# A change to a kernel

A Trainium2 kernel in raw Bass. Each change is traced through the code before it is run; then its result is given, and at the end why.

## The inputs

From the reference program:

~~~python
D_MODEL = 1024
BATCH = 1
SEQ = 512
DEPTH = 1
DEC_BATCH = 1
DEC_SEQ = 1024
PAST_LEN = 128
MIX_DIM = D_MODEL
POOL_WINDOWS = (2, 4, 8, 16)
N_POOL_GROUPS = len(POOL_WINDOWS)
POOL_DIM = MIX_DIM // 2
POOL_GROUP_DIM = POOL_DIM // N_POOL_GROUPS
N_HEADS = 8
QK_NOPE_DIM = 64
QK_ROPE_DIM = 32
V_HEAD_DIM = 64
ATTN_DIM = N_HEADS * V_HEAD_DIM
Q_LORA_RANK = 384
KV_LORA_RANK = 256
ROPE_THETA = 10000.0
Q_BLOCK = 128
IN_PROJ_DIM = POOL_DIM + Q_LORA_RANK + KV_LORA_RANK + QK_ROPE_DIM
N_EXPERTS = 16
CAPACITY_FACTOR = 2
FFN_HIDDEN = 512
LN_EPS = 1e-5
RMS_EPS = 1e-6
DEEPNORM_ALPHA = (2.0 * DEPTH) ** 0.25
DEEPNORM_BETA = (8.0 * DEPTH) ** -0.25
kernel_name = "hybrid_pool_mla_expert_choice_encoder"
_drawn_inputs = setup_inputs
def setup_inputs(seed: int = 0) -> dict:
    key = jax.random.key(seed)
    ks = jax.random.split(key, 24)
    f32 = jnp.float32
    L = DEPTH
    def nrm(k, shape, scale):
        return jax.random.normal(k, shape, f32) * scale
    return {
        "x_prompt": jax.random.normal(ks[0], (BATCH, SEQ, D_MODEL), f32),
        "x_sample": jax.random.normal(ks[1], (DEC_BATCH, DEC_SEQ, D_MODEL), f32),
        "ln_in_g": 1.0 + nrm(ks[2], (D_MODEL,), 0.02),
        "ln_in_b": nrm(ks[3], (D_MODEL,), 0.02),
        "w_in": nrm(ks[4], (L, D_MODEL, IN_PROJ_DIM), D_MODEL ** -0.5),
        "w_pool": nrm(ks[5], (L, N_POOL_GROUPS, POOL_GROUP_DIM, POOL_GROUP_DIM), POOL_GROUP_DIM ** -0.5),
        "pool_scale": 1.0 + nrm(ks[6], (L, POOL_DIM), 0.1),
        "q_norm_g": 1.0 + nrm(ks[7], (L, Q_LORA_RANK), 0.02),
        "w_uq": nrm(ks[8], (L, Q_LORA_RANK, N_HEADS * (QK_NOPE_DIM + QK_ROPE_DIM)), Q_LORA_RANK ** -0.5),
        "kv_norm_g": 1.0 + nrm(ks[9], (L, KV_LORA_RANK), 0.02),
        "w_ukv": nrm(ks[10], (L, KV_LORA_RANK, N_HEADS * (QK_NOPE_DIM + V_HEAD_DIM)), KV_LORA_RANK ** -0.5),
        "w_o": nrm(ks[11], (L, MIX_DIM, D_MODEL), MIX_DIM ** -0.5 * DEEPNORM_BETA),
        "ln1_g": 1.0 + nrm(ks[12], (L, D_MODEL), 0.02),
        "ln1_b": nrm(ks[13], (L, D_MODEL), 0.02),
        "w_router": nrm(ks[14], (L, D_MODEL, N_EXPERTS), D_MODEL ** -0.5),
        "w_gate": nrm(ks[15], (L, N_EXPERTS, D_MODEL, FFN_HIDDEN), D_MODEL ** -0.5),
        "w_up": nrm(ks[16], (L, N_EXPERTS, D_MODEL, FFN_HIDDEN), D_MODEL ** -0.5),
        "w_down": nrm(ks[17], (L, N_EXPERTS, FFN_HIDDEN, D_MODEL), FFN_HIDDEN ** -0.5 * DEEPNORM_BETA),
        "ln2_g": 1.0 + nrm(ks[18], (L, D_MODEL), 0.02),
        "ln2_b": nrm(ks[19], (L, D_MODEL), 0.02),
    }
def setup_inputs(seed=0):
    import zlib
    import numpy as np
    out = dict(_drawn_inputs(seed))
    spreads = {}
    factors = {'ln_in_b': 2.879,
     'q_norm_g': 8.0,
     'kv_norm_g': 8.0,
     'ln2_g': 24.351,
     'ln2_b': 23.88,
     'pool_scale': 4.472,
     'ln1_g': 2.677,
     'ln1_b': 3.73}
    for name, (base, spread) in spreads.items():
        noise = np.random.default_rng([zlib.crc32(name.encode()), seed]).standard_normal(out[name].shape)
        drawn = base * np.exp(spread * noise) if base else spread * noise
        out[name] = __import__('jax').numpy.asarray(drawn.astype(out[name].dtype))
    for name, factor in factors.items():
        out[name] = (out[name] * factor).astype(out[name].dtype)
    return out
~~~

## The kernel

This version passes the check below. Parts that the changes do not touch are left out, as marked.

~~~python
from contextlib import ExitStack
import concourse.bass as bass
from concourse import mybir
import numpy as np
F32, F32R, U32, I32 = mybir.dt.float32, mybir.dt.float32r, mybir.dt.uint32, mybir.dt.int32
ALU, ACT, AX = mybir.AluOpType, mybir.ActivationFunctionType, mybir.AxisListType
P = 128
D = 1024
S_SAMPLE, S_PROMPT = 1024, 512
T = S_SAMPLE + S_PROMPT
N_TILES = T // P
SAMPLE_TILES = S_SAMPLE // P
# ... lines 13 to 15 left out
QK = NOPE + ROPE
Q_RANK, KV_RANK = 384, 256
IN_DIM = POOL_DIM + Q_RANK + KV_RANK + ROPE
N_EXPERTS, FFN = 16, 512
# ... lines 20 to 23 left out
KD = D // P
# ... lines 25 to 38 left out
    for n, after in zip(numbers, numbers[1:] + [None]):
# ... lines 40 to 50 left out
def phase_project(nc, ident, dram, late, handed):
    with ExitStack() as ctx:
# ... lines 53 to 86 left out
        consts_loaded, ln_loaded = m.sem("a_consts_loaded"), m.sem("a_ln_loaded")
# ... lines 88 to 114 left out
        def _(sp):
# ... lines 116 to 144 left out
            def rows_of(t):
                name, t = ("x_sample", t) if t < SAMPLE_TILES else ("x_prompt", t - SAMPLE_TILES)
                return dram[name][t * P:(t + 1) * P, :]
# ... lines 148 to 240 left out
        def _(act):
# ... lines 242 to 256 left out
            def square(j, s):
                act.wait_ge(lat_done, 2 * (2 * j + s) + 1)
                act.wait_ge(sq_done, 2 * (2 * j + s))
                act.activation(squares[:, :], ps_lat[0][:, 0:Q_RANK], ACT.Square, scale=Q_RANK ** -0.5,
                               accum_out=mean_sq[:, s, 0:1]).then_inc(sq_done, 1)
                act.wait_ge(lat_done, 2 * (2 * j + s) + 2)
                act.wait_ge(sq_done, 2 * (2 * j + s) + 1)
                act.activation(squares[:, 0:KV_RANK], ps_lat[1][:, 0:KV_RANK], ACT.Square, scale=KV_RANK ** -0.5,
                               accum_out=mean_sq[:, s, 1:2]).then_inc(sq_done, 1)
# ... lines 266 to 270 left out
            def copy_latT(j, s):
# ... lines 272 to 278 left out
                act.activation(qT_hi[:, :, cols], qT[:, :, cols], ACT.Copy).then_inc(q_hi_done, 1)
            def copy_v(j, s, bank):
                act.wait_ge(v_done, 2 * j + s + 1)
                act.wait_ge(v_stored[s], 16 * j)
                act.activation(v_out[:, s, :, 0, :], bank[:, :].rearrange("p (h v) -> p h v", v=V_DIM), ACT.Copy).then_inc(v_hi_done, 1)
# ... lines 284 to 305 left out
            act.activation(handed.key_weights(w_hi), handed.wk_as_rows(), ACT.Copy).then_inc(handed.w_hi_done, 1)
            act.wait_ge(handed.wq_widened, 4)
            act.activation(handed.query_weights(w_hi), handed.wq_as_rows(), ACT.Copy).then_inc(handed.w_hi_done, 1)
# ... lines 309 to 315 left out
        def _(dve):
# ... lines 317 to 403 left out
            dve.wait_ge(ln_loaded, 16)
# ... lines 405 to 564 left out
def phase_attention(nc, ident, dram, late, handed):
    with ExitStack() as ctx:
# ... lines 567 to 598 left out
        neg_max = m.sb("neg_max", [P, 2, 2])
# ... lines 600 to 639 left out
        def _(sp):
            v_rows = dram["v"].rearrange("(t p) c -> p t c", p=P)
            def load_v(column, head):
                sp.dma_start(f32(v_parts[:, :, head, :, :].rearrange("p t a v -> p t (a v)")),
                             v_rows[:, :, bass.ds(column, 2 * V_DIM)]).then_inc(v_loaded[head], 16)
# ... lines 645 to 647 left out
            def load_rotary(head, cols, loaded):
                for part, to in (("hi", k_hi), ("lo", k_lo)):
                    sp.dma_start(f32(to[0:2 * ROPE, head, cols]), dram["krT_" + part][:, cols]).then_inc(loaded, 16)
# ... lines 651 to 673 left out
            def step(i, last=False):
                if last:
                    load_output_weights()
                if not last:
                    at = [sp.snap((i + 1) * 2 * size) for size in (QK, 1)]
# ... lines 679 to 742 left out
        def _(act):
            def round_key_weights(i):
                act.wait_ge(wk_loaded, 32 * (i + 1))
                act.wait_ge(k_done, 3 * i)
                act.activation(handed.key_weights(latent_hi), handed.wk_as_rows(), ACT.Copy).then_inc(w_hi_done, 1)
            def round_query_weights(i):
                act.wait_ge(wq_widened, 4 * (i + 1))
                act.wait_ge(q_done, BLOCKS * i)
                act.activation(handed.query_weights(latent_hi), handed.wq_as_rows(), ACT.Copy).then_inc(w_hi_done, 1)
            def round_q(i, b):
# ... lines 753 to 755 left out
                act.activation(q_hi[:, b % 2, :], q_work[:, :], ACT.Copy).then_inc(q_hi_done, 1)
            def round_probsT(i, n):
                unit = unit_of[n]
                for h in range(2):
                    act.wait_ge(o_done, UNITS * i + max(unit - 1, 0))
                    act.wait_ge(t_done, HALVES * i + 2 * n + h + 1)
                    act.activation(pT_hi[unit % 2][half_place(n, h)], ps_t[h][:, :].rearrange("p (k t) -> p k t", t=P),
                                   ACT.Copy).then_inc(t_hi_done, 1)
# ... lines 764 to 772 left out
            def copy_low(i, unit):
                act.wait_ge(o_done, UNITS * i + unit + 1)
                act.wait_ge(o_added, UNITS * i + max(unit - 1, 0))
                act.activation(o_low[:, unit % 2, :], ps_unit[unit][V_DIM:P, :], ACT.Copy).then_inc(o_low_copied, 1)
            def copy_inverses(i):
                act.wait_ge(inv_turned, i + 1)
                act.wait_ge(inv_stored, 16 * i)
                act.activation(inv_row[:, :], ps_q[inv_as_rows], ACT.Copy).then_inc(inv_copied, 1)
            def round_keys(i, blocks=range(3)):
                for blk in blocks:
                    act.wait_ge(k_done, 3 * i + blk + 1)
                    for head in range(2):
                        act.activation(k_hi[NOPE:P, head, blk * BLK:(blk + 1) * BLK],
                                       ps_k[blk][head * NOPE:(head + 1) * NOPE, :], ACT.Copy).then_inc(k_hi_done, 1)
# ... lines 787 to 819 left out
        def _(dve):
# ... lines 821 to 849 left out
            def rest_probsT(i, n):
# ... lines 851 to 855 left out
                for h in range(2):
                    dve.wait_ge(t_hi_done, HALVES * i + 2 * n + h + 1)
                    at = half_place(n, h)
                    nc.vector.tensor_tensor(pT_lo[unit % 2][at], ps_t[h][:, :].rearrange("p (k t) -> p k t", t=P),
                                            f32(pT_hi[unit % 2][at]), ALU.subtract).then_inc(t_lo_done, 1)
# ... lines 861 to 919 left out
        def _(pe):
# ... lines 921 to 990 left out
            def step(i, last=False):
# ... lines 992 to 1010 left out
                nc.tensor.transpose(ps_q[inv_as_rows], inv_sum[:, :, :].rearrange("p h t -> p (h t)"), ident[:, :]).then_inc(inv_turned, 1)
# ... lines 1012 to 1032 left out
class AttentionStart:
# ... lines 1034 to 1041 left out
    POOL_COLS, LATENT_COLS, REST_COLS = slice(0, 512), slice(512, 1024), slice(1024, 1024 + P)
    def queries(self, w, blk):
        return w[:, 3:6, self.POOL_COLS] if blk == 2 else w[:, 0:3, self.POOL_COLS if blk else self.LATENT_COLS]
    def keys(self, part, blk):
        if blk == 0:
            return self.first_keys[:, part * 1024:(part + 1) * 1024].rearrange("p (k t) -> p k t", k=KVT_)
        w = (self.w_hi, self.w_lo)[part]
# ... lines 1049 to 1063 left out
    def load_keys(self, sp, dram, blk):
        cols = slice(blk * 512, (blk + 1) * 512)
        for x, part in enumerate(("hi", "lo")):
            sp.dma_start(f32(self.keys(x, blk)), dram["kvT_" + part].rearrange("(k p) t -> p k t", p=P)[:, :, cols]).then_inc(self.kv_loaded[blk], 16)
    def load_queries(self, sp, dram, blk):
        cols = slice(blk * 512, (blk + 1) * 512)
        for part, w in (("hi", self.w_hi), ("lo", self.w_lo)):
            sp.dma_start(f32(self.queries(w, blk)), dram["qT_" + part].rearrange("(k p) t -> p k t", p=P)[:, :, cols]).then_inc(self.q_loaded[blk], 16)
    def load_weights(self, nc, sp, dram, q_column, head):
        w_q = dram["w_uq"].rearrange("(t p) (h c) -> p t (h c)", p=P, c=QK)
        w_k = dram["w_ukv"].rearrange("(t p) (h c) -> t p h c", p=P, c=NOPE + V_DIM)
        sp.dma_start(self.wq_raw[:, :, :, :].rearrange("p t h c -> p t (h c)"),
                     w_q[:, :, bass.ds(q_column, 2 * QK)]).then_inc(self.wq_loaded, 16)
        for k in range(KVT_):
            sp.dma_start(self.wk_raw[:, k, :, :], w_k[k][:, bass.ds(head, 2), 0:NOPE]).then_inc(self.wk_loaded, 16)
class ExpertWeights:
    CHUNK, HALF, N_CHUNKS = 2048, FFN // 2, 6
# ... lines 1081 to 1086 left out
        self.rows = [self.raw[t // 2][:, t % 2 * D:(t % 2 + 1) * D] for t in range(N_TILES)]
# ... lines 1088 to 1091 left out
    def load(self, sp, e, c):
        if c in self.DOWN:
            rows = slice((c - 4) * 2 * P, (c - 3) * 2 * P)
            src = self.dram["w_down"][bass.ds(e, 1), rows, :].rearrange("e (k p) d -> p (e k) d", p=P)
            dst = self.raw[c].rearrange("p (k d) -> p k d", d=D)
        else:
            w = self.dram["w_gate" if c in self.GATE else "w_up"]
            cols = slice(c // 2 * self.HALF, (c // 2 + 1) * self.HALF)
            src = w[bass.ds(e, 1), :, cols].rearrange("e (k p) f -> p (e k) f", p=P)
            dst = self.raw[c].rearrange("p (k f) -> p k f", f=self.HALF)
        sp.dma_start(dst, src).then_inc(self.loaded[c], 16)
def phase_mix(nc, ident, dram, route, experts, late, first_rows):
    with ExitStack() as ctx:
# ... lines 1105 to 1117 left out
        x1T = m.sb("x1T", [P, KD, P])
        GROUPS, STRIP = 4, 32
        w_router, add_groups = m.sb("w_router", [P, KD, STRIP]), m.sb("add_groups", [P, N_EXPERTS])
        logitsT, neg_max, e_logits = m.sb("logitsT", [P, P]), m.sb("router_neg_max", [P, 1]), m.sb("e_logits", [P, N_EXPERTS])
        e_sum, e_inv = m.sb("e_sum", [P, 1]), m.sb("e_inv", [P, 1])
        quarter = lambda x: slice(32 * x, 32 * x + N_EXPERTS)
        SAMPLE_LISTS, PROMPT_LISTS, ALL_LISTS = slice(0, 32 + N_EXPERTS), slice(64, 96 + N_EXPERTS), slice(0, 96 + N_EXPERTS)
        HALF_SAMPLE, HALF_PROMPT = S_SAMPLE // 2, S_PROMPT // 2
        affinity = m.sb("affinity", [P, ALL_LISTS.stop])
        affT = m.sb("affT_sample", [SAMPLE_LISTS.stop, HALF_SAMPLE])
        left = [m.sb(f"topk_left{s}", [ALL_LISTS.stop, HALF_SAMPLE]) for s in range(2)]
        value, index = m.sb("topk_value", [P, CAP_SAMPLE + CAP_PROMPT]), m.sb("topk_index", [P, CAP_SAMPLE + CAP_PROMPT], U32)
        lists = m.sb("topk_lists", [P, 2, P])
        turned_second = m.sb("topk_turned_second", [P, 2, 2, N_EXPERTS])
        first_wins, token_f = m.sb("topk_first_wins", [P, 2, N_EXPERTS]), m.sb("topk_token_f", [P, 2, N_EXPERTS])
        ps_mix = [m.ps(f"ps_mix{s}", (P, D)) for s in range(2)]
        ps_t = [m.ps(f"ps_x1T{s}") for s in range(2)]
        ps_r, ps_a = m.ps("ps_router"), m.ps("ps_affinity")
        consts_loaded, ln_loaded, filled = late.consts_loaded, m.sem("c_ln_loaded"), m.sem("c_filled")
# ... lines 1137 to 1146 left out
        wo_done, summed, stats_part, stats_done = m.sem("c_wo_done"), m.sem("c_summed"), m.sem("c_stats_part"), m.sem("c_stats_done")
        eps_added, rstd_done, centred, scaled, x1_done = (m.sem("c_" + x) for x in ("eps_added", "rstd_done", "centred", "scaled", "x1_done"))
        acc_done, groups_step = m.sem("c_acc_done"), m.sem("c_groups_step")
        x1_stored, acc_stored = [m.sem(f"c_x1_stored{s}") for s in range(2)], [m.sem(f"c_acc_stored{s}") for s in range(2)]
        t_done, t_copied, logits_done, logits_copied, logits_turned = (m.sem("c_" + x) for x in ("t_done", "t_copied", "logits_done", "logits_copied", "logits_turned"))
        r_max_done, r_exp_done, r_inv_done, r_aff_done, aff_turned, aff_copied = (
            m.sem("c_" + x) for x in ("r_max_done", "r_exp_done", "r_inv_done", "r_aff_done", "aff_turned", "aff_copied"))
        topk_step, lists_turned, lists_copied = m.sem("c_topk_step"), m.sem("c_lists_turned"), m.sem("c_lists_copied")
        values_listed = m.sem("c_values_listed")
# ... lines 1156 to 1162 stand in the diff
        def found_in(source, part):
            rows = quarter(part)
            got = source[rows, 0:CAP_SAMPLE] if part < 2 else source[rows, PROMPT_FIRST:PROMPT_FIRST + CAP_PROMPT]
            if part % 2:
                got = got[:, ::-1]
            return got if part < 2 else got.unsqueeze(1).to_broadcast([N_EXPERTS, 2, CAP_PROMPT])
        def list_row(x, part):
            to = lists[quarter(part), x, :]
            return to if part < 2 else to.rearrange("p (a c) -> p a c", a=2)
        block = ctx.enter_context(nc.Block())
        def steps(eng, step):
            for s in range(2):
                step(s)
            with eng.Fori(1, SAMPLE_TILES // 4 + 1) as i:
                for b in range(2):
                    step(2 * i + b, b)
            for s in range(SAMPLE_TILES // 2 + 2, N_TILES + 2):
                step(s)
        def has(s, lag):
            return not isinstance(s, int) or lag <= s < N_TILES + lag
        def rows_of(t):
            if not isinstance(t, int) or t < SAMPLE_TILES // 2:
                return quarter(0)
            return quarter(1 if t < SAMPLE_TILES else 2 if t < SAMPLE_TILES + 2 else 3)
        @block.sync
        def _(sp):
            def load_d(s, slot):
                sp.dma_start(d[slot], dram["dT"].rearrange("(k p) t -> p k t", p=P)[:, :, bass.ds(s * P, P)]).then_inc(d_loaded[slot], 16)
            def load_mix(s, slot):
                cols = bass.ds(s * P, P)
# ... lines 1193 to 1200 left out
            def load_x0(s, slot):
                sp.dma_start(x0[:, slot, :], dram["x0"][bass.ds(s * P, P), :]).then_inc(x0_loaded[slot], 16)
# ... lines 1203 to 1208 left out
            sp.dma_start(ln_g[:, :], dram["ln1_g"].partition_broadcast(P)).then_inc(ln_loaded, 16)
            sp.dma_start(ln_b[:, :], dram["ln1_b"].partition_broadcast(P)).then_inc(ln_loaded, 16)
            sp.wait_ge(filled, 7)
            sp.dma_start(w_router[:, :, 0:N_EXPERTS], dram["w_router"].rearrange("(k p) e -> p k e", p=P)).then_inc(ln_loaded, 16)
            load_x0(1, 1)
            def step(s, slot=None):
                slot = s % 2 if slot is None else slot
                if not isinstance(s, int) or s + 2 < N_TILES:
                    sp.wait_ge(mix_lo_done, s + 1)
                    sp.wait_ge(pool_done, s + 1)
                    if isinstance(s, int) and s + 2 == SAMPLE_TILES:
# ... lines 1220 to 1231 left out
                if has(s, 1):
                    t = s - 1
                    sp.wait_ge(x1_done, s)
                    sp.dma_start(dram["x1"][bass.ds(t * P, P), :], x1[:, 1 - slot, :]).then_inc(x1_stored[1 - slot], 16)
                    sp.wait_ge(acc_done, s)
                    sp.dma_start(dram["acc"][bass.ds(t * P, P), :], acc[:, 1 - slot, :]).then_inc(acc_stored[1 - slot], 16)
# ... lines 1238 to 1242 left out
        def _(pool):
# ... lines 1244 to 1246 left out
            pool.memset(affinity[:, :], 0.0).then_inc(filled, 1)
            pool.memset(left[(JOIN - 1) % 2][:, :], -1.0).then_inc(filled, 1)
            pool.memset(affT[:, :], -1.0).then_inc(filled, 1)
            pool.memset(lists[:, :, :], 0.0).then_inc(filled, 1)
            pool.memset(w_router[:, :, :], 0.0).then_inc(filled, 1)
            pool.wait_ge(filled, 7)
            strips = ident[:, :].rearrange("p (g c) -> p c g", g=GROUPS)[:, 0:N_EXPERTS, :]
            pool.tensor_tensor(add_groups[:, :], strips[:, :, 0], strips[:, :, 1], ALU.add).then_inc(groups_step, 1)
            for g in range(2, GROUPS):
                pool.wait_ge(groups_step, g - 1)
                pool.tensor_tensor(add_groups[:, :], add_groups[:, :], strips[:, :, g], ALU.add).then_inc(groups_step, 1)
            pool.wait_ge(ln_loaded, 48)
            def step(s, slot=None):
                slot = s % 2 if slot is None else slot
                if not has(s, 0):
# ... lines 1262 to 1276 left out
            for q, (rows, source) in enumerate(zip(first_rows.into, first_rows.sources(dram))):
                pool.wait_ge(lists_copied, q + 2)
                pool.indirect_dma_start(rows, None, source,
                                        bass.IndirectOffsetOnAxis(ap=route["rows"][q][:, 0:1], axis=0)).then_inc(first_rows.gathered[q], 16)
        @block.scalar
        def _(act):
            def round_attention(s, slot):
                act.wait_ge(mix_scaled, s + 1)
                if not isinstance(s, int) or s >= 2:
                    act.wait_ge(wo_done, s - 1)
                act.activation(mix_hi[:, slot, 4:8, :], mix_raw[:, slot, :, :], ACT.Copy).then_inc(mix_hi_done, 1)
            def round_pool(s, slot):
                act.wait_ge(pool_done, s + 1)
                act.activation(mix_hi[:, slot, 0:4, :], ps_t[0][:, :].rearrange("p (k t) -> p k t", t=P), ACT.Copy).then_inc(pool_hi_done, 1)
            for k in range(KD):
                act.wait_ge(w_loaded[k], 16)
                act.activation(w_hi[k], w_raw[k], ACT.Copy).then_inc(w_hi_done, 1)
                if k == 0:
                    round_pool(0, 0)
                elif k == 3:
                    round_attention(0, 0)
            def split_expert(c):
                act.wait_ge(wo_done, N_TILES)
                act.wait_ge(experts.loaded[c], 16)
# ... lines 1301 to 1313 stand in the diff
                if has(s, -1) and not (isinstance(s, int) and s + 1 >= N_TILES):
                    round_attention(s + 1, 1 - slot)
                    round_pool(s + 1, 1 - slot)
                if has(s, 1):
                    if not isinstance(s, int) or s >= 3:
# ... lines 1319 to 1328 stand in the diff
                            act.wait_ge(logits_done, s - 1)
# ... lines 1330 to 1335 stand in the diff
            act.wait_ge(topk_step, TOPK_STEPS - 4 - 1)
            for part in range(4):
                act.activation(list_row(1, part), found_in(value, part), ACT.Copy).then_inc(values_listed, 1)
        @block.vector
        def _(dve):
            def scale_attention(s, slot):
# ... lines 1342 to 1344 left out
            def rest_attention(s, slot):
                dve.wait_ge(mix_hi_done, s + 1)
                nc.vector.tensor_tensor(mix_lo[:, slot, 4:8, :], mix_raw[:, slot, :, :], f32(mix_hi[:, slot, 4:8, :]),
                                        ALU.subtract).then_inc(mix_lo_done, 1)
            def rest_pool(s, slot):
                dve.wait_ge(pool_hi_done, s + 1)
                nc.vector.tensor_tensor(mix_lo[:, slot, 0:4, :], ps_t[0][:, :].rearrange("p (k t) -> p k t", t=P),
                                        f32(mix_hi[:, slot, 0:4, :]), ALU.subtract).then_inc(pool_lo_done, 1)
            nc.vector.tensor_reduce(second_half[:, :], ident[:, CAP_PROMPT:2 * CAP_PROMPT], op=ALU.add, axis=AX.X).then_inc(half_known, 1)
            dve.wait_ge(consts_loaded, 32)
            nc.vector.tensor_tensor(w_pool, w_pool, pool_scale, ALU.mult).then_inc(wp_scaled, 1)
            for k in range(KD):
                dve.wait_ge(w_hi_done, k + 1)
                nc.vector.tensor_tensor(w_lo[k], w_raw[k], f32(w_hi[k]), ALU.subtract).then_inc(w_lo_done, 1)
                if k == 0:
                    rest_pool(0, 0)
                elif k == 3:
                    scale_attention(0, 0)
                    rest_attention(0, 0)
            scale_attention(1, 1)
            dve.wait_ge(ln_loaded, 48)
            dve.wait_ge(filled, 7)
            now, buffer, n_steps = affT, 0, 0
            def topk_round(r, rows, size, first=False, replace=(None, None)):
# ... lines 1369 to 1374 left out
                after = left[buffer]
                replaced, width = replace
                if replaced is not None:
                    nc.vector.match_replace(after[replaced, 0:width], value[replaced, 8 * r:8 * r + 8],
                                            now[replaced, 0:width], -1.0).then_inc(topk_step, 1)
                    n_steps += 1
                nc.vector.max_index(index[rows, 8 * r:8 * r + 8], eight, now[rows, 0:size]).then_inc(topk_step, 1)
                now, buffer = after, 1 - buffer
                n_steps += 2
# ... lines 1384 to 1410 stand in the diff
                        dve.wait_ge(acc_done, s - 1)
                        dve.wait_ge(x1_stored[slot], 16 * (s // 2) if isinstance(s, int) else 8 * (s - slot))
                    dve.wait_ge(x0_loaded[slot], 16 * (s // 2 + 1) if isinstance(s, int) else 8 * (s - slot) + 16)
                    dve.wait_ge(wo_done, s + 1)
                    nc.vector.scalar_tensor_tensor(out=x1[:, slot, :], in0=x0[:, slot, :], scalar=ALPHA, in1=ps_mix[slot][:, :],
                                                   op0=ALU.mult, op1=ALU.add).then_inc(summed, 1)
# ... lines 1417 to 1425 left out
                    dve.wait_ge(stats_done, s + 1)
                    nc.vector.scalar_tensor_tensor(out=x1[:, slot, :], in0=x1[:, slot, :], scalar=moments[:, slot, 0:1], in1=ln_g[:, :],
                                                   op0=ALU.subtract, op1=ALU.mult).then_inc(centred, 1)
                    if isinstance(s, int) and s == N_TILES - 1:
                        dve.wait_ge(x1_done, s)
                        dve.wait_ge(rstd_done, s + 1)
# ... lines 1432 to 1449 stand in the diff
            steps(dve, step)
            assert next(sample_rounds, None) is None
            dve.wait_ge(aff_copied, N_TILES)
            for r in range(JOIN, ROUNDS - 1):
                topk_round(r, ALL_LISTS, HALF_SAMPLE, replace=(ALL_LISTS, HALF_SAMPLE))
            topk_round(ROUNDS - 1, ALL_LISTS, HALF_SAMPLE, replace=(PROMPT_LISTS, HALF_PROMPT))
            for r in range(ROUNDS, JOIN + PROMPT_ROUNDS):
                topk_round(r, PROMPT_LISTS, HALF_PROMPT,
                           replace=(None, None) if r == JOIN + PROMPT_ROUNDS - 1 else (PROMPT_LISTS, HALF_PROMPT))
            n = n_steps
            dve.wait_ge(topk_step, n)
            for part, first_token in enumerate((0, HALF_SAMPLE, S_SAMPLE, S_SAMPLE + HALF_PROMPT)):
                to, got = list_row(0, part), found_in(index, part)
                if part == 0:
                    nc.vector.tensor_copy(to, got).then_inc(topk_step, 1)
                else:
                    nc.vector.tensor_scalar(to, got, float(first_token), None, ALU.add).then_inc(topk_step, 1)
            assert n + 4 == TOPK_STEPS
            dve.wait_ge(lists_turned, 1)
            by_list = lambda x: ps_r[:, x * P:(x + 1) * P].rearrange("p (q c) -> p q c", q=2)
            first, second = (lambda x: by_list(x)[:, :, 0:N_EXPERTS]), (lambda x: by_list(x)[:, :, 32:32 + N_EXPERTS])
            nc.vector.tensor_copy(turned_second[:, :, :, :], ps_r[:, 0:2 * P].rearrange("p (x q c) -> p x q c", x=2, q=2)[:, :, :, 32:32 + N_EXPERTS]).then_inc(merge_step, 1)
# ... lines 1472 to 1482 left out
            nc.vector.tensor_scalar(route["rows"][1], token_f[:, 1, :], 2.0, second_half[:, 0:1], ALU.mult, ALU.add).then_inc(lists_copied, 1)
        @block.tensor
        def _(pe):
# ... lines 1486 to 1490 left out
            def output_slices(s, slot, order):
                for n in order:
                    first = isinstance(s, int) and s == 0
                    k = (FIRST_ORDER if first else K_ORDER)[n]
                    if first:
                        pe.wait_ge(w_lo_done, n + 1)
                    for h in range(2):
                        cols = slice(h * 512, (h + 1) * 512)
                        last = three_passes(nc, ps_mix[slot][:, cols], mix_hi[:, slot, k, :], mix_lo[:, slot, k, :],
                                            w_hi[k][:, cols], w_lo[k][:, cols], n == 0, n == KD - 1)
                return last
            def step(s, slot=None):
                slot = s % 2 if slot is None else slot
                if has(s, 0):
# ... lines 1505 to 1508 left out
                    else:
                        pe.wait_ge(mix_lo_done, s + 1)
                    if not isinstance(s, int) or s >= 2:
                        pe.wait_ge(summed, s - 1)
                    output_slices(s, slot, range(0, 3))
# ... lines 1514 to 1543 stand in the diff
                        if not isinstance(s, int) or s >= 2:
                            pe.wait_ge(t_copied, 2 * (s - 1))
                        if h == 0 and not (isinstance(s, int) and s + 1 >= N_TILES):
                            pe.wait_ge(pool_lo_done, s + 2)
                        for k in range(4):
# ... lines 1549 to 1558 stand in the diff
            for x in range(2):
                last = nc.tensor.transpose(ps_r[:, x * P:(x + 1) * P], lists[:, x, :], ident[:, :])
            last.then_inc(lists_turned, 1)
class ExpertRows:
    def __init__(self, m):
        self.sample, self.prompt = m.sb("x_rows_sample", [CAP_SAMPLE, D]), m.sb("x_rows_prompt_halves", [P, D // 2])
# ... lines 1565 to 1568 left out
class OutputNorm:
    SUMS_ON_SCALAR = (2, 4, 6, 8, 10)
    ENDS_ON_VECTOR = (3, 6, 9, 11)
    def __init__(self, nc, m, dram, experts, g_wide, b_wide, unused):
        self.nc, self.dram = nc, dram
        self.rows = experts.rows
# ... lines 1575 to 1581 left out
        self.loaded_by_experts = [16 * N_EXPERTS if t < again else 0 for t in range(N_TILES)]
# ... lines 1583 to 1603 left out
    def store(self, sp, t):
        self.wait_y(sp, t)
        name, first = ("y_sample", 0) if t < SAMPLE_TILES else ("y_prompt", SAMPLE_TILES)
# ... lines 1607 to 1610 left out
    def deviations_and_sum(self, pool):
        def reciprocal_std(pair):
            at = slice(2 * pair, 2 * pair + 2)
            for t in (2 * pair, 2 * pair + 1):
                self.wait_stats(pool, t)
            pool.tensor_tensor(self.rstd[:, at], self.moments[:, at, 1], self.eps[:, :], ALU.add).then_inc(self.eps_added, 1)
            pool.wait_ge(self.eps_added, pair + 1)
            pool.tensor_tensor(self.rstd[:, at], self.rstd[:, at], self.half_neg[:, :], ALU.pow).then_inc(self.rstd_done, 1)
# ... lines 1619 to 1633 left out
    def widen(self, act, to, source):
        act.wait_ge(self.consts_loaded, 32)
        act.activation(to[:, :], source[:, :], ACT.Copy).then_inc(self.widened, 1)
    def sums(self, act, t):
# ... lines 1638 to 1640 left out
        act.activation(self.unused[:, :], a, ACT.Copy, scale=1.0 / D, accum_out=self.moments[:, t, 0:1]).then_inc(self.stats_by_scalar, 1)
        act.wait_ge(self.stats_by_scalar, done + 1)
        act.activation(self.minus_mean[:, t:t + 1], self.moments[:, t, 0:1], ACT.Copy, scale=-(D ** -0.5)).then_inc(self.stats_by_scalar, 1)
        act.wait_ge(self.stats_by_scalar, done + 2)
        act.activation(self.unused[:, :], a, ACT.Square, scale=D ** -0.5, bias=self.minus_mean[:, t:t + 1],
                       accum_out=self.moments[:, t, 1:2]).then_inc(self.stats_by_scalar, 1)
    def sums_and_scale(self, act):
        self.sums(act, 2)
        for t in range(N_TILES):
            if t not in self.ENDS_ON_VECTOR:
# ... lines 1651 to 1653 left out
                act.activation(y, y, ACT.Copy, scale=self.rstd[:, t:t + 1]).then_inc(self.scaled, 1)
# ... lines 1655 to 1694 left out
def phase_experts(nc, ident, dram, route, experts, first_rows, late):
    with ExitStack() as ctx:
# ... lines 1697 to 1700 left out
        CHUNK, HALF, N_CHUNKS = experts.CHUNK, experts.HALF, experts.N_CHUNKS
# ... lines 1702 to 1735 left out
        def _(sp):
# ... lines 1737 to 1743 left out
            sp.wait_ge(lo_done, N_CHUNKS * N_EXPERTS)
            sp.wait_ge(scattered[0], 16 * N_EXPERTS)
            for t in range(N_TILES):
                if t == SAMPLE_TILES:
                    sp.wait_ge(scattered[1], 16 * N_EXPERTS)
# ... lines 1749 to 1753 left out
        def _(pool):
            def pool_carrier():
                pool.tensor_tensor(carrier[:, :], zero[:, :], zero[:, :], ALU.add).then_inc(carried, 1)
            def copy_index(e):
                for q in range(2):
                    pool.tensor_copy(gather_at[q][:, :], route["rows"][q][:, bass.ds(e, 1)]).then_inc(index_copied, 1)
            def gather(q):
                pool.indirect_dma_start(first_rows.into[q], None, first_rows.sources(dram)[q],
                                        bass.IndirectOffsetOnAxis(ap=gather_at[q][:, 0:1], axis=0)).then_inc(gathered[q], 16)
# ... lines 1763 to 1781 left out
            def copy_lists(e, carriers):
# ... lines 1783 to 1788 left out
                for q in range(2):
                    pool.tensor_copy(scatter_at[q][:, :], route["token"][q][:, bass.ds(e, 1)]).then_inc(lists_copied, 1)
                    pool.tensor_copy(gate_now[q][:, :], route["gate"][q][:, bass.ds(e, 1)]).then_inc(lists_copied, 1)
# ... lines 1792 to 1815 left out
        def _(act):
            def split(e, c, reuse=True):
# ... lines 1818 to 1825 left out
                act.activation(w_hi[c][:, :], raw[c], ACT.Copy).then_inc(hi_done, 1)
            def round_x(e, pair):
                act.wait_ge(x_turned, 4 * e + pair + 1)
                act.activation(xT[:, pair:pair + 5:4, 0:N],
                               ps_turn[pair][:, :, 0:N], ACT.Copy).then_inc(x_hi_done, 1)
            def round_h(e, f):
                act.wait_ge(h_done, 4 * e + f + 1)
                act.activation(hT[:, f, 0:N], h[:, f % 2, :], ACT.Copy).then_inc(h_hi_done, 1)
            for pair in range(4):
                round_x(0, pair)
            def step(e, first=False, last=False):
                for f in range(FT):
                    act.wait_ge(g_done, 4 * e + f + 1)
                    act.activation(g2[:, f % 2, :], ps_g[:, N:2 * N], ACT.Copy).then_inc(g2_copied, 1)
# ... lines 1840 to 1844 left out
                    act.activation(u2[:, f % 2, :], ps_u[:, N:2 * N], ACT.Copy).then_inc(u2_copied, 1)
                    if last and f == 1:
                        act.wait_ge(x_lo_done, 4 * N_EXPERTS)
# ... lines 1848 to 1853 left out
                if last:
                    act.wait_ge(u_added, 4 * N_EXPERTS)
# ... lines 1856 to 1866 left out
                act.activation(y_s[:, :], ps_ys[:, :], ACT.Copy, scale=gate_now[0][:, :]).then_inc(ys_scaled, 1)
                act.wait_ge(yp_done, e + 1)
                act.activation(y_p_rest[:, :], ps_yp[CP:2 * CP, :], ACT.Copy, scale=gate_now[1][CP:2 * CP, :]).then_inc(yp_rest_scaled, 1)
# ... lines 1870 to 1873 left out
            act.wait_ge(ys_scaled, N_EXPERTS)
# ... lines 1875 to 1929 left out
        def _(pe):
            def turn_pair(e, pair):
# ... lines 1932 to 1938 left out
                nc.tensor.transpose(ps_turn[pair][:, :, P:P + CP], x_rows_p[:, pair * P:(pair + 1) * P], ident[:, :]).then_inc(x_turned, 1)
            def gate_or_up(ps, chunk, f, done, e=None):
                for k in range(KD):
                    if e is not None and k < 4:
                        pe.wait_ge(x_lo_done, 4 * e + k + 1)
                    at = slice(k * HALF + f % 2 * P, k * HALF + (f % 2 + 1) * P)
# ... lines 1945 to 2025 left out
def build(nc, phases="ABCD"):
# ... lines 2027 to 2035 left out
    with ExitStack() as ctx:
        m = Scope(nc, ctx)
        ident = m.sb("ident", [P, P])
        ident_zero = m.sem("ident_zero")
        with nc.Block() as block:
            @block.gpsimd
            def _(pool):
                pool.memset(ident[:, :], 0.0).then_inc(ident_zero, 1)
# ... lines 2044 to 2072 left out
~~~

## The check

Each version is built for the chip and then run in the instruction-level simulator with its race detector on. The run must end, and the outputs must be finite and agree with the reference within bounds. A version can fail by a data race, a semaphore race, a deadlock, NaN or inf, wrong values, a read of memory that it has not written, or a refusal by the build. The simulator fills memory that was never written with NaN and refuses most reads of bytes that still belong to an earlier tile.

## Change 1, to the kernel above

~~~diff
--- before.py
+++ after.py
@@ -1156,7 +1156,7 @@
         merge_step, half_known = m.sem("c_merge_step"), m.sem("c_half_known")
         FIRST_ORDER, K_ORDER = tuple(range(KD)), (4, 5, 6, 7, 0, 1, 2, 3)
         ROUNDS, PROMPT_ROUNDS = CAP_SAMPLE // 8, CAP_PROMPT // 8
-        EARLY_TOPK = {N_TILES - 3: (0, 2), N_TILES - 2: (1, 2), N_TILES - 1: (1, 1), N_TILES: (0, 3), N_TILES + 1: (0, 0)}
+        EARLY_TOPK = {N_TILES - 3: (3, 0), N_TILES - 2: (3, 0), N_TILES - 1: (3, 0), N_TILES: (3, 0), N_TILES + 1: (0, 0)}
         JOIN = sum(a + b for a, b in EARLY_TOPK.values())
         PROMPT_FIRST = 8 * JOIN
         TOPK_STEPS = 3 * (JOIN + PROMPT_ROUNDS) - 1 + 4
@@ -1301,13 +1301,14 @@
                 act.activation(experts.hi[c][:, :], experts.raw[c], ACT.Copy).then_inc(experts.hi_done, 1)
             def step(s, slot=None):
                 slot = s % 2 if slot is None else slot
+                if has(s, 2):
+                    act.wait_ge(r_max_done, s - 1)
+                    act.activation(e_logits[:, :], ps_a[:, 0:N_EXPERTS], ACT.Exp, bias=neg_max[:, :],
+                                   accum_out=e_sum[:, :]).then_inc(r_exp_done, 1)
                 if has(s, 1) and not (isinstance(s, int) and s == N_TILES):
                     act.wait_ge(rstd_done, s)
                     act.wait_ge(centred, s)
                     act.activation(x1[:, 1 - slot, :], x1[:, 1 - slot, :], ACT.Copy, scale=rstd[:, 1 - slot:2 - slot]).then_inc(scaled, 1)
-                if has(s, 2):
-                    act.wait_ge(logits_done, s - 1)
-                    act.activation(logitsT[:, :], ps_r[:, 0:P], ACT.Copy).then_inc(logits_copied, 1)
                 if isinstance(s, int) and s == N_TILES:
                     for c in range(2):
                         split_expert(c)
@@ -1319,10 +1320,6 @@
                         act.wait_ge(acc_stored[1 - slot], 16 * ((s - 1) // 2) if isinstance(s, int) else 8 * (s - 1 - (1 - slot)))
                     act.wait_ge(x1_done, s)
                     act.activation(acc[:, 1 - slot, :], x1[:, 1 - slot, :], ACT.Copy, scale=ALPHA).then_inc(acc_done, 1)
-                if has(s, 2):
-                    act.wait_ge(r_max_done, s - 1)
-                    act.activation(e_logits[:, :], ps_a[:, 0:N_EXPERTS], ACT.Exp, bias=neg_max[:, :],
-                                   accum_out=e_sum[:, :]).then_inc(r_exp_done, 1)
                 if has(s, 1):
                     for h in range(2):
                         if has(s, 2):
@@ -1330,6 +1327,8 @@
                         act.wait_ge(t_done, 2 * (s - 1) + h + 1)
                         act.activation(x1T[:, 4 * h:4 * h + 4, :], ps_t[h][:, :].rearrange("p (k t) -> p k t", t=P),
                                        ACT.Copy).then_inc(t_copied, 1)
+                    act.wait_ge(logits_done, s)
+                    act.activation(logitsT[:, :], ps_r[:, 0:P], ACT.Copy).then_inc(logits_copied, 1)
             steps(act, step)
             for c in range(2, experts.EARLY):
                 split_expert(c)
@@ -1384,27 +1383,38 @@
             sample_rounds = iter(range(JOIN))
             def early_topk(s, part):
                 if isinstance(s, int) and s in EARLY_TOPK:
-                    if part == 1 and s == N_TILES - 3:
+                    if part == 0 and s == N_TILES - 3:
                         dve.wait_ge(aff_copied, SAMPLE_TILES)
                     for _ in range(EARLY_TOPK[s][part]):
                         r = next(sample_rounds)
                         topk_round(r, SAMPLE_LISTS, HALF_SAMPLE, first=r == 0, replace=(SAMPLE_LISTS, HALF_SAMPLE))
             def step(s, slot=None):
                 slot = s % 2 if slot is None else slot
-                if has(s, -1) and not (isinstance(s, int) and s + 1 >= N_TILES):
-                    rest_attention(s + 1, 1 - slot)
-                    rest_pool(s + 1, 1 - slot)
-                early_topk(s, 0)
                 if has(s, 2):
                     dve.wait_ge(logits_turned, s - 1)
                     dve.wait_ge(r_exp_done, s - 2)
                     nc.vector.tensor_reduce(neg_max[:, :], ps_a[:, 0:N_EXPERTS], op=ALU.max, axis=AX.X, negate=True).then_inc(r_max_done, 1)
+                if has(s, -1) and not (isinstance(s, int) and s + 1 >= N_TILES):
+                    rest_attention(s + 1, 1 - slot)
+                    rest_pool(s + 1, 1 - slot)
                 if has(s, 2):
                     dve.wait_ge(r_exp_done, s - 1)
                     nc.vector.reciprocal(e_inv[:, :], e_sum[:, :]).then_inc(r_inv_done, 1)
                     dve.wait_ge(r_inv_done, s - 1)
                     dve.wait_ge(aff_turned, s - 2)
                     nc.vector.tensor_scalar(affinity[:, rows_of(s - 2)], e_logits[:, :], e_inv[:, :], None, ALU.mult).then_inc(r_aff_done, 1)
+                    dve.wait_ge(aff_turned, s - 1)
+                    rows = rows_of(s - 2)
+                    if rows == quarter(0):
+                        to = affT[rows, bass.ds((s - 2) * P, P)]
+                    elif rows == quarter(1):
+                        at = (s - 2) * P - HALF_SAMPLE
+                        to = affT[rows, at:at + P]
+                    else:
+                        at = (s - 2 - SAMPLE_TILES) % 2 * P
+                        to = left[(JOIN - 1) % 2][rows, at:at + P]
+                    nc.vector.tensor_copy(to, ps_a[rows, P:2 * P]).then_inc(aff_copied, 1)
+                early_topk(s, 0)
                 if has(s, 0):
                     if not isinstance(s, int) or s >= 2:
                         dve.wait_ge(t_done, 2 * (s - 1))
@@ -1432,18 +1442,6 @@
                         dve.wait_ge(centred, s + 1)
                         nc.vector.scalar_tensor_tensor(out=x1[:, slot, :], in0=x1[:, slot, :], scalar=rstd[:, slot:slot + 1], in1=ln_b[:, :],
                                                        op0=ALU.mult, op1=ALU.add).then_inc(x1_done, 1)
-                if has(s, 2):
-                    dve.wait_ge(aff_turned, s - 1)
-                    rows = rows_of(s - 2)
-                    if rows == quarter(0):
-                        to = affT[rows, bass.ds((s - 2) * P, P)]
-                    elif rows == quarter(1):
-                        at = (s - 2) * P - HALF_SAMPLE
-                        to = affT[rows, at:at + P]
-                    else:
-                        at = (s - 2 - SAMPLE_TILES) % 2 * P
-                        to = left[(JOIN - 1) % 2][rows, at:at + P]
-                    nc.vector.tensor_copy(to, ps_a[rows, P:2 * P]).then_inc(aff_copied, 1)
                 if not isinstance(s, int) or s + 2 < N_TILES:
                     scale_attention(s + 2, slot)
                 early_topk(s, 1)
@@ -1514,30 +1512,15 @@
                     pe.wait_ge(pool_lo_done, s + 1)
                     output_slices(s, slot, range(3, 4))
                 if has(s, 2):
-                    pe.wait_ge(t_copied, 2 * (s - 1))
-                    for k in range(KD):
-                        g = k % GROUPS
-                        last = nc.tensor.matmul(ps_r[g * STRIP:(g + 1) * STRIP, 0:P], w_router[:, k, :], x1T[:, k, :],
-                                                start=k < GROUPS, stop=k >= KD - GROUPS, tile_position=(0, g * STRIP))
-                    last.then_inc(logits_done, 1)
+                    pe.wait_ge(r_aff_done, s - 1)
+                    rows = slice(0, rows_of(s - 2).stop)
+                    nc.tensor.transpose(ps_a[rows, P:2 * P], affinity[:, rows], ident[:, :]).then_inc(aff_turned, 1)
                 if has(s, -1) and not (isinstance(s, int) and s + 1 >= N_TILES):
                     pool_product(s + 1, 1 - slot)
                 if has(s, 0):
                     if isinstance(s, int) and s == 0:
                         pe.wait_ge(mix_lo_done, 1)
                     output_slices(s, slot, range(4, 6))
-                if has(s, 2):
-                    pe.wait_ge(aff_copied, s - 2)
-                    pe.wait_ge(logits_copied, s - 1)
-                if has(s, 0):
-                    output_slices(s, slot, range(6, 7))
-                if has(s, 2):
-                    nc.tensor.matmul(ps_a[:, 0:N_EXPERTS], logitsT[:, :], add_groups[:, :], start=True, stop=True).then_inc(logits_turned, 1)
-                if has(s, 0):
-                    output_slices(s, slot, range(7, KD)).then_inc(wo_done, 1)
-                if isinstance(s, int) and s == 1:
-                    pe.wait_ge(ln_loaded, 48)
-                    pe.wait_ge(groups_step, GROUPS - 1)
                 if has(s, 1):
                     pe.wait_ge(x1_done, s)
                     for h in range(2):
@@ -1549,10 +1532,25 @@
                             last = nc.tensor.transpose(ps_t[h][:, k * P:(k + 1) * P],
                                                        x1[:, 1 - slot, (4 * h + k) * P:(4 * h + k + 1) * P], ident[:, :])
                         last.then_inc(t_done, 1)
-                if has(s, 2):
-                    pe.wait_ge(r_aff_done, s - 1)
-                    rows = slice(0, rows_of(s - 2).stop)
-                    nc.tensor.transpose(ps_a[rows, P:2 * P], affinity[:, rows], ident[:, :]).then_inc(aff_turned, 1)
+                if has(s, 0):
+                    output_slices(s, slot, range(6, 7))
+                if isinstance(s, int) and s == 1:
+                    pe.wait_ge(ln_loaded, 48)
+                    pe.wait_ge(groups_step, GROUPS - 1)
+                if has(s, 1):
+                    pe.wait_ge(t_copied, 2 * s)
+                    for k in range(KD):
+                        g = k % GROUPS
+                        last = nc.tensor.matmul(ps_r[g * STRIP:(g + 1) * STRIP, 0:P], w_router[:, k, :], x1T[:, k, :],
+                                                start=k < GROUPS, stop=k >= KD - GROUPS, tile_position=(0, g * STRIP))
+                    last.then_inc(logits_done, 1)
+                if has(s, 0):
+                    output_slices(s, slot, range(7, KD)).then_inc(wo_done, 1)
+                if has(s, 1):
+                    if not isinstance(s, int) or s >= 2:
+                        pe.wait_ge(aff_copied, s - 1)
+                    pe.wait_ge(logits_copied, s)
+                    nc.tensor.matmul(ps_a[:, 0:N_EXPERTS], logitsT[:, :], add_groups[:, :], start=True, stop=True).then_inc(logits_turned, 1)
             steps(pe, step)
             pe.wait_ge(topk_step, TOPK_STEPS)
             pe.wait_ge(values_listed, 4)
~~~

### Trace

1. The diff, in order.
- `EARLY_TOPK` becomes (3, 0) at steps 9 to 12. It touches `JOIN`, `PROMPT_FIRST`, `TOPK_STEPS` and the columns of `value` and `index`.
- Scalar `step`: the Exp moves to the front. The `logitsT` copy moves to the end under `has(s, 1)`, with `logits_done >= s`.
- Vector `step`: the max over `ps_a` comes first, then `rest_attention` and `rest_pool`, then reciprocal, affinity, the `affT`/`left` copy, and `early_topk(s, 0)`.
- Tensor `step`: the affinity transpose moves before `pool_product`. The router matmuls and the logits turn move to the end, one tile earlier (`t_copied >= 2 * s`, `logits_copied >= s`).

2. Top-k counts. The old `JOIN` is 2+3+2+3 = 10 and the new one is 12. With T = 1536, the (0, 3) entries and the capacity factor give CAP_SAMPLE = 128 and CAP_PROMPT = 64, so ROUNDS = 16 and PROMPT_ROUNDS = 8. `PROMPT_FIRST` is 96, and 96 + 64 = 160 stays within 192 columns. The rounds are 0 to 11 early, 12 to 14, 15, then 16 to 19: 20 rounds, the last without a replace. That makes 59 steps, plus 4 = 63, and `TOPK_STEPS` = 3*20 - 1 + 4 = 63. The assertion holds.

3. Do prompt columns still land in the buffer read at round 12? `(JOIN - 1) % 2` is 1 for both 10 and 12. Round 11 has `buffer` = 1, so it leaves `now = left[1]`, the same buffer that the pool engine fills with -1. Sample replaces write rows 0 to 47 and prompt copies write rows 64 up, so they are disjoint.

4. Is the first early round fed in time? At s = 9 the copy of tile 7 now precedes `early_topk(s, 0)`, making `aff_copied` 8. `dve.wait_ge(aff_copied, SAMPLE_TILES)` needs exactly 8. The moved condition `part == 0` matches the entry (3, 0).

5. Router buffers. `x1T` is refilled only after `logits_done >= s - 1`, the previous tile. The matmul waits for `t_copied >= 2 * s`, both halves of tile s - 1. `ps_r` is rewritten only after the previous step's wait on `logits_copied`. The ranges at the ends: s = 1 handles tile 0 behind `ln_loaded` 48 and `groups_step` 3; s = 12 handles tile 11; s = 13 has only `has(s, 2)`.

6. Bank of `ps_a`. The logits turn in step s waits for `aff_copied >= s - 1`, so the vector read of columns P:2P is finished. The affinity transpose waits for `r_aff_done >= s - 1`, which follows `r_exp_done >= s - 1`, so the Exp read and the max read are finished. The vector copy waits for `aff_turned >= s - 1`. The Trainium skill warns of collisions per bank and quadrant, and these accesses are chained.

7. Can step 2 finish, now that the affinity transpose precedes `pool_product`? Steps 0 and 1 lack `has(s, 2)`. Step 2 is the first trip of the Fori, i = 1, b = 0, where `has` is true for every lag.
- Tensor queue in step 2: slices 0 to 3, then `pe.wait_ge(r_aff_done, s - 1)`, that is >= 1, then the transpose, and only then `pool_product(s + 1, 1 - slot)` for tile 3.
- `r_aff_done` has one writer: the vector `tensor_scalar` into `affinity`. Its first execution is in vector step 2.

8. Vector queue in step 2: `logits_turned >= 1` is met by tensor step 1, `r_exp_done >= 0` passes, and the max gives `r_max_done` 1. Next `rest_attention(3)` waits for `mix_hi_done >= 4`, then `rest_pool(3)` runs `dve.wait_ge(pool_hi_done, s + 1)` with argument 3, that is >= 4. The reciprocal and the affinity stand after that on the same queue, and the skill's PSUM page describes the VectorE queue as strict FIFO.

9. Scalar queue in step 2: the Exp waits for `r_max_done >= 1`, which is met. Scaling tile 1 needs `rstd_done` and `centred` of step 1. `round_attention(3)` needs `mix_scaled >= 4`, which vector step 1 supplied with `scale_attention(3)`, and `wo_done >= 2` from tensor step 1. Then `round_pool(3)` runs `act.wait_ge(pool_done, s + 1)`, that is >= 4, before the copy that makes `pool_hi_done` 4.

10. Who makes `pool_done` 4? The body of `pool_product` is left out. Its call sites print `pool_product(s + 1, ...)` in each tensor step: tile 1 in step 0, tile 2 in step 1, tile 3 in step 2. `round_pool` reads `ps_t[0]`, its product, for one tile per count, and the sync queue gates its next load on `pool_done >= s + 1`. So a count of 4 means tile 3, issued in tensor step 2 behind the wait of step 7. An extra product ahead would also overwrite `ps_t[0]` before it was rounded.

11. The cycle: tensor waits for `r_aff_done` 1; vector must first pass `pool_hi_done` 4; scalar must first see `pool_done` 4; that is behind the tensor wait. Did the old order have it? There `pool_product` stood behind only `t_copied` and the router matmuls, and the affinity transpose came last in the step, so the vector engine was released first. Other waits on the ring have no second writer in printed lines.

12. Weighing: the top-k counts, `left` parity, `x1T`, `ps_r` and `ps_a` orderings all close. The cycle of step 11 does not depend on timing and is met in the first trip of the loop, before any early top-k round. Only the hidden body of `pool_product` could alter it, and the per-tile counts leave little room. The forecast is a hang.

Verdict before the run: it deadlocks (chance of passing: 4 in 100).

### Result

The version deadlocked.

~~~text
DeadlockException: Deadlock detected!
simulate(): machine quiescent with 13 timeline(s) still parked — deadlock:
  Core 0: PE waits for DVE, DVE waits for ACT, ACT waits for PE.
  The program has branches, so an instruction said to be still to come may never run.
  Core 0: PE is stuck at I-7398 (Matmult, kernel.py:1517): c_r_aff_done (Sem169) is 0 and must be >= 1. DVE I-6783 (TensorScalarPtr, kernel.py:1405) would add 1, but comes 3 instructions after I-6778, where DVE is stuck; 9 more instructions would add to it.
  Core 0: DVE is stuck at I-6778 (TensorTensor, kernel.py:1350): c_pool_hi_done (Sem230) is 3 and must be >= 4. ACT I-6480
~~~

## Trying a fix

Step 11 found this ring. PE at line 1517 has `c_r_aff_done` 0 of 1, and DVE at line 1350 has `c_pool_hi_done` 3 of 4; the ACT entry is cut off. `pool_product` must precede the affinity transpose, which keeps its early place before slices 4 and 5.

~~~diff
--- before.py
+++ after.py
@@ -1512,10 +1512,10 @@
                     pe.wait_ge(pool_lo_done, s + 1)
                     output_slices(s, slot, range(3, 4))
+                if has(s, -1) and not (isinstance(s, int) and s + 1 >= N_TILES):
+                    pool_product(s + 1, 1 - slot)
                 if has(s, 2):
                     pe.wait_ge(r_aff_done, s - 1)
                     rows = slice(0, rows_of(s - 2).stop)
                     nc.tensor.transpose(ps_a[rows, P:2 * P], affinity[:, rows], ident[:, :]).then_inc(aff_turned, 1)
-                if has(s, -1) and not (isinstance(s, int) and s + 1 >= N_TILES):
-                    pool_product(s + 1, 1 - slot)
                 if has(s, 0):
                     if isinstance(s, int) and s == 0:
~~~

In step 2 `pool_product(3)` no longer waits for the affinity, so ACT rounds it, DVE passes `rest_pool(3)` and then releases the transpose. `ps_t[0]` is free, since the router matmuls of step s - 1 waited for `t_copied >= 2 * (s - 1)`. The later waits on `x1_done`, `t_copied`, `aff_copied` and `logits_copied` look acyclic. The remaining risk is a wait in the left-out Pool or sync lines, or a race that the deadlock hid. Chance of passing: 87 in 100.

The patched version passed the check.

The pass confirms that the ring is gone and that no second fault shows in the simulator; the patched version was not run on a chip. The patch cures the fault and adds no wait. It gives up one part of the change, the transpose ahead of `pool_product`. "`pool_product` must precede the affinity transpose" is too strong: by the printed waits, placing `rest_pool` after the affinity `tensor_scalar` would also open the ring.

## Why change 1 failed

The deciding rule is that a wait holds back everything issued later on an in-order queue, so a queue must not wait for a result that needs one of its own later instructions. It comes from the code's waits and, for VectorE, the strict FIFO that the trace took from the Trainium skill. Before the change the affinity transpose stood last in the PE step, after `pool_product`. A chip would hang too: these are real semaphore waits, and no printed line adds to them from outside the ring (not run). The increment of `pool_done` itself is in the left-out body of `pool_product`; the message reports only that ACT waits for PE.

The trace in hindsight. The forecast of a hang was right. Steps 7 to 10 decided it, and step 11 joined them.

Step 11 is false in one phrase: "stood behind only `t_copied` and the router matmuls". The old order also put `mix_lo_done`, `summed` and `pool_lo_done` before `pool_product`; the comparison survives, since none is `r_aff_done`.

Step 2 rested on CAP_SAMPLE and CAP_PROMPT, whose definitions are left out; 2 * 1024 / 16 = 128 and 2 * 512 / 16 = 64 agree. The "(0, 3) entries" that step 2 names have no part in that arithmetic: they only count early rounds. Step 9 assumed the unprinted body of `scale_attention`, and step 10 inferred that `pool_product` counts once per tile, which the message's count fits. The pass of the patched version supports steps 2 to 6 on top-k counts and buffers in the simulator.

To carry over. When an engine's wait is moved earlier in a software-pipelined step, list what that engine now issues after it, and check that the queue which meets the wait does not first need, directly or through a third engine, one of those delayed instructions.
